# A change to a kernel

A Trainium2 kernel in raw Bass. Each change is traced through the code before it is run; then its result is given, and at the end why.

## The inputs

From the reference program:

~~~python
D_MODEL = 1024
BATCH = 1
SEQ = 256
DEPTH = 2
EPS = 1e-6
ROPE_THETA = 10000.0
MIX_WIDTH = 1024
RET_HEADS = 4
RET_HEAD_DIM = 128
RET_WIDTH = RET_HEADS * RET_HEAD_DIM
RET_CHUNK = 128
HGRN_HEADS = 4
HGRN_DK = 128
HGRN_DV = 128
HGRN_WIDTH = HGRN_HEADS * HGRN_DK
HGRN_CHUNK = 64
AB_IN = 4 * RET_WIDTH + 4 * HGRN_WIDTH
SB_HEADS = 4
SB_HEAD_DIM = 128
SB_WIDTH = SB_HEADS * SB_HEAD_DIM
DIFF_HEADS = 4
DIFF_QK_DIM = 64
DIFF_V_DIM = 128
DIFF_WIDTH = DIFF_HEADS * DIFF_V_DIM
CD_IN = 3 * SB_WIDTH + 3 * DIFF_WIDTH
Q_BLOCK = 128
N_GROUPS = 4
EXPERTS_PER_GROUP = 8
N_EXPERTS = N_GROUPS * EXPERTS_PER_GROUP
TOP_K = 2
EXPERT_FF = 512
ROW_BLOCK = 256
kernel_name = "hybrid_ret_hgrn2_stickbreak_diffattn_hiermoe"
F32 = jnp.float32
~~~

The reference program's inputs, by name, type and shape:

~~~text
x: float32 [1, 256, 1024]
positions: int32 [1, 256]
norm_mix: float32 [2, 1024]
norm_ffn: float32 [2, 1024]
w_in_ab: float32 [1, 1024, 4096]
w_out_ab: float32 [1, 1024, 1024]
ret_gnorm: float32 [1, 4, 128]
hgrn_lb_logits: float32 [3, 512]
hgrn_onorm: float32 [1, 4, 128]
w_in_cd: float32 [1, 1024, 3072]
w_out_cd: float32 [1, 1024, 1024]
diff_qnorm: float32 [1, 64]
diff_knorm: float32 [1, 64]
diff_lam_q1: float32 [1, 64]
diff_lam_k1: float32 [1, 64]
diff_lam_q2: float32 [1, 64]
diff_lam_k2: float32 [1, 64]
diff_subln: float32 [1, 128]
router_group_w: float32 [2, 1024, 4]
router_group_b: float32 [2, 4]
router_expert_w: float32 [2, 1024, 32]
router_expert_b: float32 [2, 32]
w_gate: float32 [2, 32, 1024, 512]
w_up: float32 [2, 32, 1024, 512]
w_down: float32 [2, 32, 512, 1024]
~~~

## The kernel

This version passes the check below. Parts that the changes do not touch are left out, as marked.

~~~python
from contextlib import ExitStack
import math
import numpy as np
import concourse.bass as bass
from concourse import mybir
ALU = mybir.AluOpType
ACT = mybir.ActivationFunctionType
F32 = mybir.dt.float32
I32 = mybir.dt.int32
AX = mybir.AxisListType.X
P = 128
SEQ = 256
# ... lines 13 to 25 left out
N_EXPERTS = N_GROUPS * PER_GROUP
# ... lines 27 to 32 left out
FIRST_CONSTS = P + 96
KEPT_CONSTS = FIRST_CONSTS + 2 * P + SEQ + 32 + N_EXPERTS
# ... lines 35 to 39 left out
UNITS_IN = (8, 6)
# ... lines 41 to 100 left out
def build(nc, t, where, const_width, stop_after=4):
    with ExitStack() as ctx:
# ... lines 103 to 106 left out
        ring = sb("ring", [P, RING, UNIT])
        wide = sb("wide", [P, WIDE * UNIT])
        consts = sb("consts", [P, KEPT_CONSTS])
        x = sb("x", [P, TC, D])
        h = sb("h", [P, TC, KC, P])
        mixed = sb("mixed", [P, TC, D])
        small = sb("small", [P, 96])
        pos_i = sb("pos_i", [P, TC], I32)
        rope = sb("rope", [P, 2, TC, 96])
        psum = ctx.enter_context(nc.psum_tensor("psum", [P, 8, 512], F32))
        arena_w = (WIDE - 1) * UNIT
        taken = {}
        def part(who, width, shape=None, **dims):
            a = taken.get(who, 0)
            taken[who] = a + width
            assert taken[who] <= (arena_w, UNIT)[who == "last"], (who, taken)
            a += arena_w * (who == "last")
            v = wide[:, a:a + width]
            return v.rearrange(shape, **dims) if shape else v
        hT = part("last", KC * SEQ, "p (c t) -> p c t", c=KC)
        gain = part("last", D)
        def const(name):
            a, b = where[name]
            if b <= KEPT_CONSTS:
                return consts[:, a:b]
            tables, start = (masks0, KEPT_CONSTS) if b <= LAYER1_CONSTS else (masks1, LAYER1_CONSTS)
            return tables[:, a - start:b - start]
        ident, before, from_on = const("ident"), const("before"), const("from_on")
        ones = const("ones")
        sin_t, cos_t = rope[:, 0], rope[:, 1]
        qT = part("mix", 1024, "p (h t) -> p h t", h=HEADS)
        kT = part("mix", 1024, "p (h t) -> p h t", h=HEADS)
        q2T = part("mix", 1024, "p (h t) -> p h t", h=HEADS)
        k2T = part("mix", 1024, "p (h t) -> p h t", h=HEADS)
        val = part("mix", 1024, "p (c n) -> p c n", c=TC)
        val2 = part("mix", 1024, "p (c n) -> p c n", c=TC)
        st = part("mix", 2 * TRI, "p (b n) -> p b n", b=2)
        keep_mix = taken["mix"]
        cumf = part("mix", 1024, "p (h t) -> p h t", h=HEADS)
        tmp = part("mix", 1024)
        st2 = part("mix", HEADS * TRI, "p (h n) -> p h n", h=HEADS)
        by_head = lambda a: a.rearrange("p (h t) -> p h t", h=HEADS)
        h_halves = h[:, :, :, :].rearrange("p a b s -> p a (b s)")
        levels = [by_head(h_halves[:, 0, :]), by_head(h_halves[:, 1, :])]
        levels += [part("mix", 1024, "p (h t) -> p h t", h=HEADS) for _ in range(2)]
        near_q = part("last", 1024, "p (h t) -> p h t", h=HEADS)
        LAYER1_CONSTS = where["strict_add"][0]
        masks0 = part("mix", LAYER1_CONSTS - KEPT_CONSTS)
        retg = part("mix", 2 * GROUP_W, "p (a n) -> p a n", a=2)
        taken["mix1"] = keep_mix
        h_flat = h[:, :, :, :].rearrange("p a b s -> p (a b s)")
        sta = h_flat[:, 0:HEADS * TRI].rearrange("p (h n) -> p h n", h=HEADS)
        sbe = h_flat[:, HEADS * TRI:(HEADS + 1) * TRI]
        sbz = part("mix1", 2 * TRI, "p (b n) -> p b n", b=2)
        sbl = part("mix1", TRI)
        dss = part("mix1", 4 * TRI, "p (b c n) -> p b c n", b=2, c=2)
        dff = part("mix1", 2 * TRI, "p (b n) -> p b n", b=2)
        tmp1 = part("mix1", 1024)
        tmp2 = part("mix1", 1024)
        masks1 = part("mix1", const_width - LAYER1_CONSTS)
        diff_aT = part("mix1", HEADS * TRI, "p (h n) -> p h n", h=HEADS)
        sel = sb("sel", [P, TC, P])[:, :, :]
        selw = sb("selw", [P, TC, P])[:, :, :]
        spread = sb("spread", [P, TC, P])[:, :, :]
        sig = sb("sig", [P, FF])[:, :]
        y_sb = sb("y_sb", [P, D])[:, :]
        near_k = by_head(y_sb)
        rt = sb("rt", [P, 512])[:, :]
        rank = sb("rank", [P, TC, N_EXPERTS + TILE])[:, :, :]
        wtab = sb("wtab", [P, TC, N_EXPERTS + TILE])[:, :, :]
        picked = sb("picked", [P, TC, N_EXPERTS])[:, :, :]
        xT = mixed[:, 0, :].rearrange("p (c s) -> p c s", c=KC)
        act_h = mixed[:, 1, 0:FF].rearrange("p (c s) -> p c s", c=FC)
        actT = mixed[:, 1, FF:2 * FF].rearrange("p (c s) -> p c s", c=FC)
        rw = sb("rw", [P, 2, KC, 36])
        rb = sb("rb", [P, 2, 36])
        gcol = sb("gcol", [P, 2, KC])
        lbt = sb("lbt", [P, 3, HEADS])
        lbw = sb("lbw", [P, 4, HEADS])
        dg = sb("dg", [P, 2, 64])
        dlam = sb("dlam", [P, 4, 64])
        subln = sb("subln", [P, HD])
        over_i = sb("over_i", [P, 2], I32)
        names = ["small_landed", "x_landed", "first_landed", "pos_landed", "lb_landed", "masks_landed", "consts_landed", "gain_landed", "gain_used", "unit_used", "stored",
                 "act_turn", "dve_turn", "rope_args", "rope_ready", "pos_ready",
                 "squares", "normed", "h_turned", "hT_ready", "lb_in", "lb_exp",
                 "f_sig", "f_ready", "f_log", "cum_ready", "q_sig", "mid_in", "mid_exp", "level_in", "level_exp", "near_ready",
                 "levels_ready", "scores_done", "st_ready", "pv_done", "sq_out", "out_used",
                 "roped", "turned", "turned_sb", "val_ready", "gate_sig", "gated", "mix_turned", "mixT_ready",
                 "out_first", "added", "finished", "finished_first",
                 "stick_abs", "stick_log", "stick_l", "stick_r", "stick_arg", "stick_a",
                 "diff_in", "diff_max", "diff_exp", "diff_a", "diff_turned", "diff_aT", "lam_dot", "lam_exp",
                 "logits_done", "group_max", "group_exp", "top_diff", "top_exp", "picked_ready", "ranks_done",
                 "route_ready", "norm_sq", "root_in", "root_out", "router_ready", "x_turned", "xT_first", "xT_second"]
        S = {n: sem(n) for n in names}
        proj_used = [sem(f"proj_used{i}") for i in range(2)]
        unit_landed = [sem(f"unit_landed{i}") for i in range(RING + WIDE)]
        over_landed = {(l, i): sem(f"over{l}_landed{i}") for l in range(2) for i in range(OVER_BUFFERS)}
        MOE_NAMES = ["sel_ready", "gathered", "xT_ready", "sig_ready", "act_ready",
                     "turned", "actT_ready", "y_ready", "spread_done", "round_done", "added",
                     "turn", "used"]
        M = {l: {n: sem(f"moe{l}_{n}") for n in MOE_NAMES} for l in range(2)}
        block = ctx.enter_context(nc.Block())
        n_moe = QUADS * PER_QUAD
        in_turn = []
        for l in range(2):
            in_turn += [(l, n, p) for n, p in enumerate(PLACES_IN[l] + PLACES_OUT)]
            in_turn += [(l, UNITS_IN[l] + UNITS_OUT + u, PLACES_MOE[u % len(PLACES_MOE)]) for u in range(n_moe)]
        def unit_base(layer):
            return layer * (UNITS_IN[0] + UNITS_OUT + n_moe)
        def moe_base(layer):
            return unit_base(layer) + UNITS_IN[layer] + UNITS_OUT
        def unit_place(layer, n):
            l, m, place = in_turn[unit_base(layer) + n]
            assert (l, m) == (layer, n)
            return place
        def expert_unit(layer, u):
            return UNITS_IN[layer] + UNITS_OUT + u
        def unit_free(layer, n):
            place = unit_place(layer, n)
            return max((i + 1 for i in range(unit_base(layer) + n) if in_turn[i][2] == place), default=0)
        def unit_landings(layer, n):
            place = unit_place(layer, n)
            return 16 * sum(in_turn[i][2] == place for i in range(unit_base(layer) + n + 1))
        def last_use(layer, place):
            return max(i + 1 for i in range(unit_base(layer), moe_base(layer) + n_moe) if in_turn[i][2] == place)
        def slot(layer, n):
            place = unit_place(layer, n)
            return ring[:, place, :] if place < RING else wide[:, (place - RING) * UNIT:(place - RING + 1) * UNIT]
        def group_buffer(b):
            return ring[:, 2 * b:2 * b + 2, :].rearrange("p u (h n) -> p (u h) n", n=HALF)
        def wait_unit(eng, layer, n):
            eng.wait_ge(unit_landed[unit_place(layer, n)], unit_landings(layer, n))
        def and_wait(eng, instruction, signal, value):
            instruction.then_inc(signal, 1)
            eng.wait_ge(signal, value)
        def proj(g):
            return psum[:, 2 * (g % 2):2 * (g % 2) + 2, :]
        def wait_projected(eng, n):
            eng.wait_ge(S["unit_used"], n if n <= UNITS_IN[0] else unit_base(1) + n - UNITS_IN[0])
        def flat(a):
            return a.rearrange("p a b -> p (a b)")
        def heads(a):
            return a.rearrange("p c (h d) -> p c h d", h=HEADS)
        @block.sync
        def _(sp):
            w_in = (t["w_in_ab"], t["w_in_cd"])
            w_out = (t["w_out_ab"], t["w_out_cd"])
            def load_unit(layer, n, dst_cols, src):
                if unit_free(layer, n):
                    sp.wait_ge(S["unit_used"], unit_free(layer, n))
                sp.dma_start(dst_cols(slot(layer, n)), src).then_inc(unit_landed[unit_place(layer, n)], 16)
            def load_expert_unit(layer, u):
                quad, matrix, j = u // PER_QUAD, u // TILE % MATRICES, u % TILE
                w, rows = (("w_gate", KC), ("w_up", KC), ("w_down", FC))[matrix]
                if (quad, matrix) in QUARTERED:
                    part_ = slice(j * (rows // 4), (j + 1) * (rows // 4))
                    src = t[w][layer, quad * TILE:(quad + 1) * TILE].rearrange("e (p c) n -> p e c n", c=rows)[:, :, part_, :]
                    load_unit(layer, expert_unit(layer, u), lambda s: s.rearrange("p (e n) -> p e n", e=TILE),
                              src.rearrange("p e c n -> p e (c n)"))
                else:
                    src = t[w][layer, quad * TILE + j].rearrange("(p c) n -> p (c n)", c=rows)
                    load_unit(layer, expert_unit(layer, u), lambda s: s, src)
            def group_source(layer, quad, j):
                w, rows = (("w_gate", KC), ("w_up", KC), ("w_down", FC))[j // 2]
                part_ = slice((j % 2) * (rows // 2), (j % 2 + 1) * (rows // 2))
                src = t[w][layer, bass.ds(quad * TILE, TILE)].rearrange("e (p c) n -> p e c n", c=rows)[:, :, part_, :]
                return src.rearrange("p e c n -> p e (c n)")
            sp.dma_start(x[:, :, :], t["x"].rearrange("b (c p) d -> p (b c) d", p=P)).then_inc(S["x_landed"], 16)
            sp.dma_start(consts[:, 0:FIRST_CONSTS], t["consts"][:, 0:FIRST_CONSTS]).then_inc(S["first_landed"], 16)
            sp.dma_start(gain[:, :], t["norm_mix"][0:1, :].broadcast_to([P, D])).then_inc(S["gain_landed"], 16)
            def load_in(layer, n):
                b = BLOCKS[layer][n]
                src = w_in[layer][0].rearrange("(p c) n -> p c n", c=KC)[:, :, b * 512:(b + 1) * 512]
                load_unit(layer, n, lambda s: s.rearrange("p (c n) -> p c n", c=KC), src)
            load_in(0, 0)
            with nc.allow_non_contiguous_dma("small tables"):
                sp.dma_start(pos_i[:, :], t["positions"].rearrange("b (c p) -> p (b c)", p=P)).then_inc(S["pos_landed"], 16)
# ... lines 285 to 290 stand in the diff
                    (retg[:, 1, :], t["hgrn_onorm"].rearrange("a h d -> a (h d)").broadcast_to([P, GROUP_W])),
                    (dg[:, 0, :], t["diff_qnorm"].broadcast_to([P, 64])),
                    (dg[:, 1, :], t["diff_knorm"].broadcast_to([P, 64])),
                    (dlam[:, 0, :], t["diff_lam_q1"].broadcast_to([P, 64])),
                    (dlam[:, 1, :], t["diff_lam_k1"].broadcast_to([P, 64])),
                    (dlam[:, 2, :], t["diff_lam_q2"].broadcast_to([P, 64])),
                    (dlam[:, 3, :], t["diff_lam_k2"].broadcast_to([P, 64])),
                    (subln[:, :], t["diff_subln"].broadcast_to([P, HD])),
                ]
                for l in range(2):
                    small_loads.append((gcol[:, l, :], t["norm_ffn"][l].rearrange("(c p) -> p c", p=P)))
                    small_loads.append((rw[:, l, :, 0:4], t["router_group_w"][l].rearrange("(c p) n -> p c n", p=P)))
                    small_loads.append((rw[:, l, :, 4:36], t["router_expert_w"][l].rearrange("(c p) n -> p c n", p=P)))
                    small_loads.append((rb[:, l, 0:4], t["router_group_b"][l:l + 1, :].broadcast_to([P, 4])))
                    small_loads.append((rb[:, l, 4:36], t["router_expert_b"][l:l + 1, :].broadcast_to([P, 32])))
                for dst, src in small_loads:
                    sp.dma_start(dst, src).then_inc(S["small_landed"], 16)
# ... lines 308 to 314 stand in the diff
                    sp.dma_start(masks1, t["consts"][:, LAYER1_CONSTS:]).then_inc(S["masks_landed"], 16)
                sp.wait_ge(S["gain_used"], 2 * layer + 1)
                sp.dma_start(gain[:, :], t["norm_ffn"][layer:layer + 1, :].broadcast_to([P, D])).then_inc(S["gain_landed"], 16)
                for n in range(UNITS_OUT):
                    rows = slice(512 * OUT_ORDER[layer][n], 512 * (OUT_ORDER[layer][n] + 1))
                    src = w_out[layer][0, rows, :].rearrange("(c p) n -> p c n", p=P)
                    load_unit(layer, UNITS_IN[layer] + n, lambda s: s.rearrange("p (c n) -> p c n", c=4), src)
                mb = moe_base(layer)
                for u in range(4):
                    load_expert_unit(layer, u)
                sp.wait_ge(S["gated"], 2 * (layer + 1))
                for u in range(4, 10):
                    load_expert_unit(layer, u)
                sp.wait_ge(S["logits_done"], layer + 1)
                sp.wait_ge(S["normed"], TC * (2 * layer + 2))
                for u in range(10, n_moe):
                    load_expert_unit(layer, u)
                sp.wait_ge(S["route_ready"], layer + 1)
                count = sp.value_load(over_i[0:1, layer:layer + 1], min_val=0, max_val=SEQ)
                with sp.If(count > SLOTS):
                    sp.wait_ge(S["unit_used"], mb + n_moe)
                    m = M[layer]
                    def over_group(n, quad, j):
                        if not (isinstance(n, int) and n == 0 and j < OVER_BUFFERS):
                            sp.wait_ge(m["used"], n * GROUPS + (j + 1 - OVER_BUFFERS))
                        sp.dma_start(group_buffer(j % OVER_BUFFERS), group_source(layer, quad, j)).then_inc(
                            over_landed[layer, j % OVER_BUFFERS], 16)
                    for j in range(GROUPS):
                        over_group(0, 0, j)
                    with sp.Fori(1, QUADS) as i:
                        for j in range(GROUPS):
                            over_group(i, i, j)
                    with sp.Fori(1, OVER_ROUNDS) as r:
                        with sp.Fori(0, QUADS) as i:
                            for j in range(GROUPS):
                                over_group(r * QUADS + i, i, j)
                    sp.wait_ge(m["used"], OVER_ROUNDS * QUADS * GROUPS)
                with sp.Else():
                    sp.nop()
                if layer == 0:
                    sp.wait_ge(S["gain_used"], 2)
                    sp.wait_ge(S["unit_used"], last_use(0, RING + WIDE - 1))
                    sp.dma_start(gain[:, :], t["norm_mix"][1:2, :].broadcast_to([P, D])).then_inc(S["gain_landed"], 16)
            sp.wait_ge(S["finished"], 1)
            sp.dma_start(t["out"].rearrange("b (c p) d -> p (b c) d", p=P), x[:, :, :]).then_inc(S["stored"], 16)
            sp.wait_ge(S["stored"], 16)
        ACC, GATE, UP, YB = 0, 4, 5, 6
        def wait_matrices(eng, layer, rnd, i, matrices):
            if isinstance(rnd, int):
                eng.wait_ge(S["unit_used"], i * PER_QUAD + (moe_base(layer) + matrices * TILE))
            else:
                eng.wait_ge(M[layer]["used"], (rnd - 1) * (QUADS * GROUPS) + i * GROUPS + 2 * matrices)
        def start_sums(pe, layer, rnd):
            pe.wait_ge(M[layer]["y_ready"], 2 * (rnd * (QUADS + 1) + 1))
            for b in range(4):
                pe.matmul(psum[:, ACC + b, :], spread[:, 0, :], y_sb[:, 0:512], start=True, stop=False,
                          skip_group_check=True)
        def moe_pe(pe, layer, over, rnd):
            m = M[layer]
            n17, n16 = rnd * (QUADS + 1), rnd * QUADS
            mb = moe_base(layer)
            def gather(chunks=KC):
                for c in range(chunks):
                    for tc in range(TC):
                        mm = pe.matmul(psum[:, YB + c // 4, (c % 4) * P:(c % 4 + 1) * P], h[:, tc, c, :],
                                       sel[:, tc, :], start=tc == 0, stop=tc == TC - 1)
                mm.then_inc(m["gathered"], 1)
            def spread_back():
                for tc in range(TC):
                    for n in range(2):
                        mm = pe.matmul(psum[:, ACC + 2 * tc + n, :], spread[:, tc, :],
                                       y_sb[:, 512 * n:512 * (n + 1)], start=False, stop=False,
                                       skip_group_check=True)
                mm.then_inc(m["spread_done"], 1)
            def over_matrix(i, matrix, out, inp, rows, width):
                for j in range(2):
                    b = (2 * matrix + j) % OVER_BUFFERS
                    pe.wait_ge(over_landed[layer, b], (((rnd - 1) * QUADS + i) * (GROUPS // OVER_BUFFERS)
                                                       + ((2 * matrix + j) // OVER_BUFFERS + 1)) * 16)
                    w = group_buffer(b).rearrange("p e (c n) -> p e c n", n=width)
# ... lines 395 to 402 left out
            def matrix(i, matrix, out, inp, rows, width):
# ... lines 404 to 408 left out
                for c in range(rows):
                    if quartered and c % per == 0:
                        wait_unit(pe, layer, units[c // per])
                    for n in range(width // 512):
                        for e in range(TILE):
# ... lines 414 to 420 left out
                            if not quartered and c == rows - 1 and n == width // 512 - 1:
                                mm.then_inc(S["unit_used"], 1)
                    if quartered and (c + 1) % per == 0:
                        mm.then_inc(S["unit_used"], 1)
# ... lines 425 to 476 left out
        def moe_dve(dve, layer, over, rnd, after_one_hots=None):
# ... lines 478 to 547 left out
        def norm_apply(dve, n):
            dve.wait_ge(S["gain_landed"], 16 * (n + 1))
# ... lines 550 to 555 left out
            nc.vector.memset(small[:, 4:5], 0.0).then_inc(S["gain_used"], 1)
# ... lines 557 to 588 left out
        def _(pe):
            def project(layer, n, meanwhile=None):
                g = (0, UNITS_IN[0])[layer] + n
# ... lines 592 to 607 left out
                mm.then_inc(S["unit_used"], 1)
# ... lines 609 to 632 left out
            def project_out(layer, meanwhile):
                for half in range(2):
                    pe.wait_ge(S["mixT_ready"], 2 * layer + half + 1)
                    wait_unit(pe, layer, UNITS_IN[layer] + half)
                    w = slot(layer, UNITS_IN[layer] + half).rearrange("p (c n) -> p c n", c=4)
# ... lines 638 to 647 left out
                    mm.then_inc(S["unit_used"], 1)
# ... lines 649 to 672 left out
            pe.wait_ge(S["first_landed"], 16)
# ... lines 674 to 804 left out
        def _(act):
# ... lines 806 to 840 left out
            act.wait_ge(S["x_landed"], 16)
# ... lines 842 to 959 left out
        def _(pool):
            for layer in range(2):
                pool.wait_ge(S["gain_landed"], 16 * (2 * layer + 2))
# ... lines 963 to 968 left out
                nc.gpsimd.memset(small[:, 62 + layer:63 + layer], 0.0).then_inc(S["gain_used"], 1)
        @block.vector
        def _(dve):
# ... lines 972 to 976 left out
            def finish_mixer(layer):
                dve.wait_ge(S["mix_turned"], 2 * layer + 2)
                keep_mixT(layer, 1, V.tensor_copy).then_inc(S["mixT_ready"], 1)
                for tc in range(TC):
                    if tc == 0:
                        dve.wait_ge(S["out_first"], layer + 1)
                    else:
                        dve.wait_ge(S["unit_used"], moe_base(layer))
# ... lines 985 to 1053 left out
                turn(V.tensor_tensor(s32, s32, e_in, ALU.add))
                turn(V.tensor_reduce(m2, s32, AX, ALU.max))
                first_at(hot2, s32, m2, 32)
                for tc in range(TC):
                    r = V.scalar_tensor_tensor(picked[:, tc], hot2[:, tc], one(sc, tc), hot1[:, tc], ALU.is_equal, ALU.add)
                r.then_inc(S["picked_ready"], 1)
                V.tensor_tensor(rt[:, 8:10], m2, m1, ALU.subtract).then_inc(S["top_diff"], 1)
                dve.wait_ge(S["picked_ready"], layer + 1)
                turn(V.tensor_tensor(hot2, picked, hot1, ALU.subtract))
                dve.wait_ge(S["ranks_done"], 2 * layer + 1)
                turn(V.scalar_tensor_tensor(rank[:, :, 0:32], psum[:, 5, 0:64].rearrange("p (c n) -> p c n", c=TC), 1.0, picked,
                                            ALU.add, ALU.mult))
            def largest_count(layer):
                sc = rt[:, 18:19]
                dve.wait_ge(S["ranks_done"], 2 * layer + 2)
                turn(V.tensor_reduce(sc[:, 0:1], psum[:, 4, 0:32], AX, ALU.max))
                and_wait(dve, V.tensor_copy(over_i[:, layer:layer + 1], sc[:, 0:1]), S["route_ready"], layer + 1)
            def gates(layer):
                def r3(at, n):
                    return rt[:, at:at + TC * n].rearrange("p (c n) -> p c n", c=TC)
                largest_count(layer)
                gl, gs, pg, w1, w2 = r3(0, 4), rt[:, 12:14], rt[:, 20:22], rt[:, 22:24], rt[:, 24:26]
                hot1, hot2 = r3(320, 32), r3(384, 32)
                dve.wait_ge(S["group_exp"], layer + 1)
                turn(V.tensor_reduce(gs, gl, AX, ALU.add))
                turn(V.reciprocal(pg, gs))
                dve.wait_ge(S["top_exp"], layer + 1)
                turn(V.tensor_scalar(w1, rt[:, 8:10], 1.0, None, ALU.add))
                turn(V.reciprocal(w1, w1))
                turn(V.tensor_tensor(w1, w1, pg, ALU.mult))
                turn(V.tensor_tensor(w2, w1, rt[:, 8:10], ALU.mult))
                for tc in range(TC):
                    r = V.tensor_scalar(hot1[:, tc], hot1[:, tc], w1[:, tc:tc + 1], None, ALU.mult)
                turn(r)
                for tc in range(TC):
                    r = V.scalar_tensor_tensor(wtab[:, tc, 0:32], hot2[:, tc], w2[:, tc:tc + 1], hot1[:, tc], ALU.mult, ALU.add)
                turn(r)
            def take_over_rounds(layer):
                with dve.If(dve.value_load(over_i[0:1, layer:layer + 1], min_val=0, max_val=SEQ) > SLOTS):
                    with dve.Fori(0, OVER_ROUNDS) as r:
                        m = M[layer]
                        V.tensor_scalar(rank[:, :, :], rank[:, :, :], -float(SLOTS), None, ALU.add).then_inc(m["round_done"], 1)
                        dve.wait_ge(m["round_done"], r + 1)
                        moe_dve(dve, layer, 1, r + 1)
                with dve.Else():
                    dve.nop()
            dve.wait_ge(S["x_landed"], 16)
            norm_root(dve, turn, 0)
            norm_apply(dve, 0)
            dve.wait_ge(S["first_landed"], 16)
            dve.wait_ge(S["pos_landed"], 16)
            hT_half(0)
            turn(V.tensor_copy(small[:, 5:7], pos_i[:, :]))
            for tc in range(TC):
                turn(V.tensor_scalar(sin_t[:, tc, :], const("inv_freq"), small[:, 5 + tc:6 + tc], None, ALU.mult))
            turn(V.tensor_scalar(cos_t, sin_t, 1 / (2 * math.pi), ROUND, ALU.mult, ALU.add))
            turn(V.tensor_scalar(cos_t, cos_t, -ROUND, None, ALU.add))
            turn(V.scalar_tensor_tensor(sin_t, cos_t, -TWO_PI_HI, sin_t, ALU.mult, ALU.add))
            turn(V.scalar_tensor_tensor(sin_t, cos_t, -TWO_PI_LO, sin_t, ALU.mult, ALU.add))
            and_wait(dve, V.tensor_scalar(sin_t, sin_t, 3.14159, -3.14159, ALU.min, ALU.max), S["rope_args"], 1)
            dve.wait_ge(S["lb_landed"], 16)
            lb4 = small[:, 44:48]
            turn(V.tensor_tensor(lb4, lbt[:, 0, :], lbt[:, 1, :], ALU.max))
            turn(V.tensor_tensor(lb4, lb4, lbt[:, 2, :], ALU.max))
            and_wait(dve, V.tensor_tensor(lbt[:, :, :], lbt[:, :, :], lb4.unsqueeze(1).broadcast_to([P, 3, HEADS]), ALU.subtract),
                     S["lb_in"], 1)
            dve.wait_ge(S["lb_exp"], 1)
            turn(V.tensor_tensor(lb4, lbt[:, 0, :], lbt[:, 1, :], ALU.add))
            turn(V.tensor_tensor(lb4, lb4, lbt[:, 2, :], ALU.add))
            turn(V.reciprocal(lb4, lb4))
            turn(V.tensor_tensor(lbw[:, 0, :], lbt[:, 0, :], lb4, ALU.mult))
            turn(V.tensor_scalar(lbw[:, 1, :], lbw[:, 0, :], -1.0, 1.0, ALU.mult, ALU.add))
            dve.wait_ge(S["rope_ready"], 1)
            turn(V.tensor_tensor(cos_t, cos_t, cos_t, ALU.mult))
            turn(V.tensor_scalar(cos_t, cos_t, -2.0, 1.0, ALU.mult, ALU.add))
            dve.wait_ge(S["f_sig"], 1)
            for hd in range(HEADS):
                cols = slice(hd * SEQ, (hd + 1) * SEQ)
                V.tensor_scalar(tmp[:, cols], tmp[:, cols], lbw[:, 1, hd:hd + 1], lbw[:, 0, hd:hd + 1], ALU.mult, ALU.add)
                r = V.tensor_scalar(k2T[:, hd, :], cumf[:, hd, :], lbw[:, 1, hd:hd + 1], None, ALU.mult)
# ... lines 1134 to 1140 stand in the diff
            sub = flat(cumf).rearrange("p (i s) -> p i s", s=SUB)
            V.tensor_tensor(tmp.rearrange("p (i s) -> p i s", s=SUB), sub,
                            sub[:, :, SUB // 2 - 1].unsqueeze(2).broadcast_to([P, HEADS * NSUB, SUB]),
                            ALU.subtract).then_inc(S["mid_in"], 1)
            def sides(a, width):
                v = flat(a).rearrange("p (i b s) -> p i b s", b=2, s=width)
                return v[:, :, 0, :], v[:, :, 1, :]
            for width, x_level in zip(LEVELS, levels):
                keys, queries = sides(cumf, width)
                key_part, query_part = sides(x_level, width)
                border = keys[:, :, width - 1].unsqueeze(2).broadcast_to([P, HEADS * SEQ // (2 * width), width])
                V.tensor_tensor(key_part, border, keys, ALU.subtract)
                V.tensor_tensor(query_part, queries, border, ALU.subtract).then_inc(S["level_in"], 1)
            dve.wait_ge(S["q_sig"], 1)
            and_wait(dve, V.tensor_tensor(flat(q2T), flat(proj(1)), flat(q2T), ALU.mult), proj_used[1], 1)
            dve.wait_ge(S["mid_exp"], 1)
            V.tensor_tensor(flat(near_k), flat(near_k), flat(k2T), ALU.mult)
            V.tensor_tensor(flat(near_q), flat(near_q), flat(q2T), ALU.mult).then_inc(S["near_ready"], 1)
            for i, (width, x_level) in enumerate(zip(LEVELS, levels)):
                dve.wait_ge(S["level_exp"], i + 1)
                for dst, src in zip(sides(x_level, width), (sides(k2T, width)[0], sides(q2T, width)[1])):
                    r = V.tensor_tensor(dst, dst, src, ALU.mult)
                r.then_inc(S["levels_ready"], 1)
            def rope_ret(g, col):
                wait_projected(dve, g + 1)
                t12 = tmp.rearrange("p (a c h d) -> p a c h d", a=2, c=TC, h=HEADS)
                and_wait(dve, rope_by_head(heads(proj(g)), heads(mixed[:, :, col:col + GROUP_W]), HD, slice(0, 64),
                                           t12[:, 0], t12[:, 1]), S["roped"], g - 1)
                V.memset(small[:, 4:5], 0.0).then_inc(proj_used[g % 2], 1)
            def mask(k, dst, table):
                dve.wait_ge(S["scores_done"], k + 1)
                V.tensor_tensor(dst, psum[:, 4 + k % 2, 0:TRI], table, ALU.mult).then_inc(S["st_ready"], 1)
            def silu_gate(g, dst):
                dve.wait_ge(S["gate_sig"], g - 5)
                and_wait(dve, V.tensor_tensor(dst, flat(proj(g)), dst, ALU.mult), proj_used[g % 2], 4)
            def gated_norm(which, bank, col):
                dve.wait_ge(S["sq_out"], which + 1)
                r = inverse_rms(tmp.rearrange("p (n d) -> p n d", d=HD), 20 + 8 * which, 8, HD)
                out = mixed[:, :, col:col + GROUP_W]
                o = heads(psum[:, bank:bank + 2, :])
                and_wait(dve, V.tensor_tensor(heads(out), o, r.rearrange("p (c h) -> p c h", c=TC).unsqueeze(3)
                                              .broadcast_to([P, TC, HEADS, HD]), ALU.mult), S["out_used"], which + 1)
                g = retg[:, which, :].unsqueeze(1).broadcast_to([P, TC, GROUP_W])
                turn(V.tensor_tensor(out, out, g, ALU.mult))
            def gate_it(which, gate, col):
                out = mixed[:, :, col:col + GROUP_W]
                V.tensor_tensor(out, out, gate.rearrange("p h t -> p (h t)").rearrange("p (c n) -> p c n", c=TC),
# ... lines 1188 to 1193 stand in the diff
            mask(2, st2[:, 2, :], const("causal_scale"))
            for hd in range(HEADS):
                if hd >= 2:
                    dve.wait_ge(S["pv_done"], hd - 1)
                mask(3 + hd, st[:, hd % 2, :], decay(hd))
            mask(7, st2[:, 3, :], const("causal_scale"))
            dve.wait_ge(S["small_landed"], 16 * N_SMALL)
            for l in range(2):
                V.tensor_tensor(rw[:, l], rw[:, l], gcol[:, l, :].unsqueeze(2).broadcast_to([P, KC, 36]),
                                ALU.mult).then_inc(S["router_ready"], 1)
            gated_norm(0, 6, 0)
            silu_gate(6, flat(kT))
            gate_it(0, kT, 0)
            gated_norm(1, 4, GROUP_W)
            silu_gate(7, flat(qT))
            gate_it(1, qT, GROUP_W)
            finish_mixer(0)
            route(0)
            moe_dve(dve, 0, 0, 0, gates)
            take_over_rounds(0)
            turn(V.memset(small[:, 4:5], 0.0))
            V.memset(small[:, 4:5], 0.0).then_inc(S["finished_first"], 1)
            norm_root(dve, turn, 2)
            norm_apply(dve, 2)
            hT_half(2)
            for i in range(2):
                turn(V.tensor_tensor(dlam[:, 2 * i, :], dlam[:, 2 * i, :], dlam[:, 2 * i + 1, :], ALU.mult))
                r = V.tensor_reduce(small[:, 40 + i:41 + i], dlam[:, 2 * i, :], AX, ALU.add)
            and_wait(dve, r, S["lam_dot"], 1)
            dve.wait_ge(S["lam_exp"], 1)
            neg_lam = small[:, 42:43]
            turn(V.tensor_tensor(neg_lam, small[:, 41:42], small[:, 40:41], ALU.subtract))
            turn(V.tensor_scalar(neg_lam, neg_lam, -LAM_INIT, None, ALU.add))
            def stick_in(hd):
                z = sbz[:, hd % 2, :]
                dve.wait_ge(S["scores_done"], 12 + hd + 1)
                turn(V.scalar_tensor_tensor(z, psum[:, 4, 0:TRI], SCALE, const("strict_add"), ALU.mult, ALU.add))
                and_wait(dve, V.scalar_tensor_tensor(sbe, z, -1.0, z, ALU.mult, ALU.max), S["stick_abs"], hd + 1)
            def stick_l(hd):
                dve.wait_ge(S["stick_log"], hd + 1)
                and_wait(dve, V.scalar_tensor_tensor(sbl, sbz[:, hd % 2, :], 0.0, sbe, ALU.max, ALU.add), S["stick_l"], hd + 1)
            def stick_out(hd):
                dve.wait_ge(S["stick_r"], hd + 1)
                and_wait(dve, V.tensor_tensor(sta[:, hd, :], sbz[:, hd % 2, :], psum[:, 5, 0:TRI], ALU.subtract),
                         S["stick_arg"], hd + 1)
            def qk_norm_rope(n):
                g = 8 + n
                dve.wait_ge(S["norm_sq"], n + 1)
                r = inverse_rms(tmp1.rearrange("p (n d) -> p n d", d=64), 44, 16, 64)
                by = lambda a: a.rearrange("p c (h d) -> p c h d", d=64)
                y = tmp1.rearrange("p (c n d) -> p c n d", c=TC, d=64)
                and_wait(dve, V.tensor_tensor(y, by(proj(g)), r.rearrange("p (c n) -> p c n", c=TC).unsqueeze(3)
                                              .broadcast_to([P, TC, 8, 64]), ALU.mult), proj_used[g % 2], 5)
                turn(V.tensor_tensor(tmp1.rearrange("p (n d) -> p n d", d=64), tmp1.rearrange("p (n d) -> p n d", d=64),
                                     dg[:, n, :].unsqueeze(1).broadcast_to([P, 16, 64]), ALU.mult))
                t12 = tmp2.rearrange("p (a c h d) -> p a c h d", a=2, c=TC, d=32)
                and_wait(dve, rope_by_head(y, by(mixed[:, :, n * GROUP_W:(n + 1) * GROUP_W]), 64, slice(64, 96),
                                           t12[:, 0], t12[:, 1]), S["roped"], 3 + n)
            def diff_in(hd):
                dve.wait_ge(S["scores_done"], 8 + hd + 1)
                s = dss[:, hd % 2]
                and_wait(dve, V.scalar_tensor_tensor(s, psum[:, 6:8, 0:TRI], -SCALE_DIFF,
                                                     const("causal_add").unsqueeze(1).broadcast_to([P, 2, TRI]),
                                                     ALU.mult, ALU.subtract), S["diff_in"], hd + 1)
                at = 8 + 16 * (hd % 2)
                V.tensor_reduce(small[:, at:at + 2], s[:, :, 0:P], AX, ALU.min)
                V.tensor_reduce(small[:, at + 2:at + 4], s[:, :, P:TRI], AX, ALU.min).then_inc(S["diff_max"], 1)
            def diff_out(hd):
                dve.wait_ge(S["diff_exp"], hd + 1)
                if hd >= 2:
                    dve.wait_ge(S["diff_turned"], hd - 1)
                s, a = dss[:, hd % 2], dff[:, hd % 2, :]
                at = 12 + 16 * (hd % 2)
                turn(V.reciprocal(small[:, at:at + 4], small[:, at:at + 4]))
                seconds = small[:, at:at + 4].rearrange("p (t c) -> p t c", c=2)[:, :, 1]
                turn(V.tensor_scalar(seconds, seconds, neg_lam, None, ALU.mult))
                for tc, cols in enumerate((slice(0, P), slice(P, TRI))):
                    r = V.tensor_scalar(a[:, cols], s[:, 0, cols], small[:, at + 2 * tc:at + 2 * tc + 1], None, ALU.mult)
                turn(r)
                for tc, cols in enumerate((slice(0, P), slice(P, TRI))):
# ... lines 1274 to 1290 left out
            dve.wait_ge(S["masks_landed"], 16)
# ... lines 1292 to 1324 left out
def kernel(**inputs):
# ... lines 1326 to 1328 left out
    consts, where = shape_constants()
    arrays = {f"in_{n}": np.ascontiguousarray(inputs[n]) for n in PARAMS}
    arrays["in_consts"] = consts
# ... lines 1332 to 1334 left out
    build(nc, t, where, consts.shape[1])
    r = run_bass_kernel_spmd(nc, [arrays], core_ids=[0])
    return r.results[0]["out"]
~~~

## The check

Each version is built for the chip and then run in the instruction-level simulator with its race detector on. The run must end, and the outputs must be finite and agree with the reference within bounds. A version can fail by a data race, a semaphore race, a deadlock, NaN or inf, wrong values, a read of memory that it has not written, or a refusal by the build. The simulator fills memory that was never written with NaN and refuses most reads of bytes that still belong to an earlier tile.

## Change 1, to the kernel above

~~~diff
--- before.py
+++ after.py
@@ -285,6 +285,8 @@
                 sp.dma_start(lbt[:, :, :], t["hgrn_lb_logits"].rearrange("r (h p) -> p r h", p=P)).then_inc(S["lb_landed"], 16)
                 load_in(0, 1)
                 sp.dma_start(consts[:, FIRST_CONSTS:], t["consts"][:, FIRST_CONSTS:KEPT_CONSTS]).then_inc(S["consts_landed"], 16)
+                load_in(0, 2)
+                load_in(0, 3)
                 sp.dma_start(masks0, t["consts"][:, KEPT_CONSTS:LAYER1_CONSTS]).then_inc(S["consts_landed"], 16)
                 small_loads = [
                     (retg[:, 0, :], t["ret_gnorm"].rearrange("a h d -> a (h d)").broadcast_to([P, GROUP_W])),
@@ -308,7 +310,7 @@
             assert len(small_loads) == N_SMALL
             for layer in range(2):
                 base = unit_base(layer)
-                for n in range(2 if layer == 0 else 0, UNITS_IN[layer]):
+                for n in range(4 if layer == 0 else 0, UNITS_IN[layer]):
                     load_in(layer, n)
                 if layer == 1:
                     sp.wait_ge(S["finished_first"], 1)
@@ -1134,7 +1136,7 @@
             turn(r)
             and_wait(dve, V.tensor_scalar(tmp, tmp, F_FLOOR, None, ALU.max), S["f_ready"], 1)
             dve.wait_ge(S["f_log"], 1)
-            dve.wait_ge(S["consts_landed"], 32)
+            dve.wait_ge(S["consts_landed"], 16)
             for hd in range(HEADS):
                 r = V.tensor_tensor_scan(cumf[:, hd, :], ones, tmp[:, hd * SEQ:(hd + 1) * SEQ], 0.0, ALU.mult, ALU.add)
             and_wait(dve, r, S["cum_ready"], 1)
@@ -1188,6 +1190,7 @@
                                 ALU.mult).then_inc(S["gated"], 1)
             decay = lambda hd: const("decay")[:, hd * TRI:(hd + 1) * TRI]
             rope_ret(2, 0)
+            dve.wait_ge(S["consts_landed"], 32)
             mask(0, st2[:, 0, :], const("causal_scale"))
             rope_ret(3, GROUP_W)
             mask(1, st2[:, 1, :], const("causal_scale"))
~~~

### Trace

1. The hunks in order.
 - Hunk 1: `load_in(0, 2)` and `load_in(0, 3)` are issued on the SP queue between the kept-constants load and the `masks0` load. They touch two weight slots, `unit_landed` of their places, and possibly a wait on `unit_used`.
 - Hunk 2: the layer-0 loop starts at 4 instead of 2.
 - Hunk 3: the VectorE wait on `consts_landed` before the scan drops from 32 to 16.
 - Hunk 4: a wait for `consts_landed` at 32 is added after `rope_ret(2, 0)`, before `mask(0, ...)`.

2. Are the layer-0 units loaded once each, in order? Units 0 and 1 come from the earlier calls, 2 and 3 from the added ones, and `range(4, 8)` gives 4, 5, 6, 7. `UNITS_IN[0]` is 8, so eight loads remain and `unit_landings` keeps its counts, because the order inside `in_turn` is the order of issue. Nothing is doubled or skipped.

3. Could the moved loads block SP for ever? `load_unit` waits only where `unit_free` is nonzero. `PLACES_IN` is not printed, so whether units 2 and 3 wait is unseen. If they did, at most units 0 to 2 would have to be used by PE. Their visible inputs, `x`, the first constants and `gain`, are issued before on SP. PE's body is left out, so no more can be said; no printed line closes a cycle.

4. New position of the `masks0` load: its destination is `part("mix", LAYER1_CONSTS - KEPT_CONSTS)`, a range of `wide` allocated after `cumf`, `tmp`, `st2` and two levels, so it overlaps none of those. It is still issued before the mixer's masking, only later in time. The address does not change.

5. What does `ones` need? `const("ones")` resolves to `consts[:, a:b]` if it ends at or before `KEPT_CONSTS`, and the top-level `const("ones")` is taken before `masks0` exists, so it must lie in `consts`. The scan `V.tensor_tensor_scan(cumf[:, hd, :], ones, ...)` therefore needs only the first of the two `consts_landed` loads, or `first_landed`. The intent of 16 is that this load is complete.

6. Does 16 mean that? The increments on `consts_landed` are `sp.dma_start(consts[:, FIRST_CONSTS:], ...).then_inc(S["consts_landed"], 16)` and `sp.dma_start(masks0, ...).then_inc(S["consts_landed"], 16)`. The Trainium skill's DMA page says that each participating engine posts its own +1 as its data lands, and that two DMAs in flight sharing one semaphore can meet a wait for the first one's count before the first has fully landed. With, for example, 10 from the constants and 6 from `masks0`, the value reads 16 while 6 engines' shares of `ones` are missing.

7. Are the two ever kept apart? Between them SP issues two weight loads. `load_unit` waits, if at all, on `unit_used`, incremented by PE after projections; no printed wait by SP on `consts_landed` stands between. Being on one queue does not help: the same page says completion is not FIFO per issuing engine. A bigger weight load in between is elapsed time, not an order. VectorE's own waits before the scan (`f_log`, `lb_exp`, `rope_ready`, `f_sig`) depend on other loads and engines; none of the printed ones names the constants load. So the wait at 16 can be met by increments of either DMA.

8. How did the code stand before? The wait at 32 equals the total of both loads, so any mixture of increments summed to 32 means both landed. Elsewhere the code gives separate semaphores, `masks_landed` and `first_landed`, or waits for the full total, `16 * N_SMALL`. `gain_landed` is reissued only after `gain_used` waits.

9. The added wait for 32: `mask(0, st2[:, 0, :], const("causal_scale"))` comes after it, and every later mask follows on the same queue, so table reads from `masks0` on VectorE in the printed part have a full-count wait ahead. Hunk 4 is sound by itself.

10. Weighing: the moved loads and the later wait hold as far as printed. The lowered wait is met by mixed increments of two DMAs on one semaphore, with nothing that orders the second issue after the first landing. That fault is structural rather than a matter of one schedule. The stale read of `ones` is its consequence and would be named second, as a race on SBUF or unwritten bytes. The forecast is a semaphore race at the `consts_landed` wait for 16.

Verdict before the run: it fails with a semaphore race (chance of passing: 8 in 100).

### Result

The version failed with a semaphore race.

~~~text
SemaphoreRace: DVE (I-4777) waits for semaphore $106 consts_landed >= 16, which can be met by SP (I-59) (incremented it to 16) and also by SP (I-62) (incremented it to 32): on hardware the wait may pass after either.
~~~

## Trying a fix

Steps 6 and 7 found this fault. In the message, DVE (I-4777) is the lowered wait for 16, SP (I-59) the load of `consts[:, FIRST_CONSTS:]`, and SP (I-62) the load of `masks0`. The repair must order I-62 behind I-59's landing; an SP wait does so and keeps the total of 32.

~~~diff
--- before.py
+++ after.py
@@ -288,4 +288,5 @@
                 load_in(0, 2)
                 load_in(0, 3)
+                sp.wait_ge(S["consts_landed"], 16)
                 sp.dma_start(masks0, t["consts"][:, KEPT_CONSTS:LAYER1_CONSTS]).then_inc(S["consts_landed"], 16)
                 small_loads = [
~~~

SP issues the `masks0` load only after the first 16 increments, so its increments come after all that the VectorE wait counts. The total stays 32 for the added wait and for any left-out one. SP waits only for a DMA it has already issued, so no deadlock should follow. The remaining risk is another race that the first message hid, perhaps from the two moved unit loads, whose places are not printed. That risk looks small. Chance of passing: 91 in 100.

The patched version passed the check.

The run confirms that ordering the two loads removes the race and that no second fault shows; the patched version was not run on a chip. It cures the fault with more order than needed: `masks0` and every later SP load now wait for the constants, and that overlap is given up. "The repair must order I-62 behind I-59's landing" is too strong: a semaphore for `masks0` alone, awaited before `mask(0, ...)`, would also serve, provided that any wait for `consts_landed` at 32 in the left-out lines is changed with it.

## Why change 1 failed

Where the increments it counts are those of a DMA still in flight, a wait for at least a count is safe against an increment that it did not count only if that increment is ordered after the wait or after the increments it counted. Before the change, 32 was the total of both loads, so it could not be met early.

A chip could be harmed, by the rule of the Trainium skill's DMA page that step 6 cites. The scan could then read part of `consts` stale: the first load brings only `FIRST_CONSTS` = `P + 96` = 224 columns, and a `ones` as wide as the scan's 256 columns does not fit in them.

The trace in hindsight. Steps 6 and 7 decided it, and both hold. Step 5's "so it must lie in `consts`" holds: `masks0` and `LAYER1_CONSTS` are assigned later in the same function, so a call with `b > KEPT_CONSTS` would fail there on an unassigned name. Steps 3 and 7 rested on left-out lines: `PLACES_IN`, PE's body. The failing run settles that no wait on the way orders the two loads. Step 5's alternative that `first_landed` might cover `ones` falls away by the printed widths. The stale read in step 10, the fault's consequence, is gone in the patched version.

To carry over. When a wait on a semaphore shared by several DMAs in flight is lowered from their total to one load's share, check that nothing issued later can raise the same semaphore before the first load has landed; otherwise give each load its own, or make the issuing engine wait, before it issues the next, until the first load has landed or the lowered wait has passed.
